# A change to a kernel

A Trainium2 kernel in raw Bass. Each change is traced through the code before it is run; then its result is given, and at the end why.

## The inputs

From the reference program:

~~~python
D_MODEL = 2048
BATCH = 1
SEQ = 256
DEPTH = 1
CHUNK = 64
Q_BLOCK = 128
MIX_WIDTH = D_MODEL
MLA_HEADS = 8
MLA_Q_RANK = 512
MLA_KV_RANK = 256
MLA_NOPE_DIM = 128
MLA_ROPE_DIM = 64
MLA_V_DIM = 128
FOX_HEADS = 8
FOX_HEAD_DIM = 128
D_FF = 5632
MACARON_WEIGHT = 0.5
ROPE_THETA = 10000.0
EPS = 1e-6
N_MOD = 9
FOX_WIDTH = FOX_HEADS * FOX_HEAD_DIM
IN_SIZES = (MLA_Q_RANK, MLA_KV_RANK, MLA_ROPE_DIM, FOX_WIDTH, FOX_WIDTH, FOX_WIDTH, FOX_HEADS)
IN_WIDTH = sum(IN_SIZES)
IN_OFFSETS = tuple(int(v) for v in np.cumsum(IN_SIZES)[:-1])
kernel_name = "hybrid_mla_fox_macaron_adaln_block"
_drawn_inputs = setup_inputs
def setup_inputs(seed: int = 0) -> dict:
    key = jax.random.key(seed)
    ks = jax.random.split(key, 32)
    f32 = jnp.float32
    L, D = DEPTH, D_MODEL
    def w(k, shape, fan_in, mult=1.0):
        return jax.random.normal(k, shape, f32) * (mult * fan_in ** -0.5)
    def gain(k, dim):
        return 1.0 + 0.05 * jax.random.normal(k, (L, dim), f32)
    return {
        "x": jax.random.normal(ks[0], (BATCH, SEQ, D), f32),
        "c": jax.random.normal(ks[1], (BATCH, D), f32),
        "w_ada": w(ks[2], (L, D, N_MOD * D), D, 0.5),
        "b_ada": 0.02 * jax.random.normal(ks[3], (L, N_MOD * D), f32),
        "g_ffn1_pre": gain(ks[4], D),
        "g_ffn1_post": gain(ks[5], D),
        "w1_gate": w(ks[6], (L, D, D_FF), D),
        "w1_up": w(ks[7], (L, D, D_FF), D),
        "w1_down": w(ks[8], (L, D_FF, D), D_FF),
        "g_mix_pre": gain(ks[9], D),
        "g_mix_post": gain(ks[10], D),
        "w_in": w(ks[11], (L, D, IN_WIDTH), D),
        "b_forget": jax.random.uniform(ks[12], (L, FOX_HEADS), f32, 1.0, 4.0),
        "g_q_a": gain(ks[13], MLA_Q_RANK),
        "w_uq": w(ks[14], (L, MLA_Q_RANK, MLA_HEADS * (MLA_NOPE_DIM + MLA_ROPE_DIM)), MLA_Q_RANK),
        "g_kv_a": gain(ks[15], MLA_KV_RANK),
        "w_ukv": w(ks[16], (L, MLA_KV_RANK, MLA_HEADS * (MLA_NOPE_DIM + MLA_V_DIM)), MLA_KV_RANK),
        "w_o": w(ks[17], (L, MIX_WIDTH, D), MIX_WIDTH),
        "g_ffn2_pre": gain(ks[18], D),
        "g_ffn2_post": gain(ks[19], D),
        "w2_gate": w(ks[20], (L, D, D_FF), D),
        "w2_up": w(ks[21], (L, D, D_FF), D),
        "w2_down": w(ks[22], (L, D_FF, D), D_FF),
    }
def setup_inputs(seed=0):
    import zlib
    import numpy as np
    out = dict(_drawn_inputs(seed))
    spreads = {}
    factors = {'g_ffn1_pre': 5.306,
     'g_ffn1_post': 6.992,
     'g_mix_pre': 3.447,
     'g_mix_post': 3.882,
     'g_q_a': 8.0,
     'g_kv_a': 6.447,
     'g_ffn2_pre': 5.647,
     'g_ffn2_post': 8.0}
    for name, (base, spread) in spreads.items():
        noise = np.random.default_rng([zlib.crc32(name.encode()), seed]).standard_normal(out[name].shape)
        drawn = base * np.exp(spread * noise) if base else spread * noise
        out[name] = __import__('jax').numpy.asarray(drawn.astype(out[name].dtype))
    for name, factor in factors.items():
        out[name] = (out[name] * factor).astype(out[name].dtype)
    return out
~~~

## The kernel

This version passes the check below. Parts that the changes do not touch are left out, as marked.

~~~python
from contextlib import ExitStack
import numpy as np
import concourse.bass as bass
from concourse import mybir
F32 = mybir.dt.float32
F32R = mybir.dt.float32r
BF16 = mybir.dt.bfloat16
ALU = mybir.AluOpType
ACT = mybir.ActivationFunctionType
AX_X = mybir.AxisListType.X
P = 128
SEQ = 256
TT = SEQ // P
# ... lines 14 to 23 left out
NB = 512
# ... lines 25 to 30 left out
C_ID, C_TRI, C_ONE = 0, P, 2 * P
# ... lines 32 to 112 left out
def build(nc, A, const, out):
    pl, tp, taken, order = make_plan()
    ctx = ExitStack()
    with ctx:
        def sb(name, shape, dt=F32):
            return ctx.enter_context(nc.sbuf_tensor(name, shape, dt))
        def sem(name):
            return ctx.enter_context(nc.semaphore(name))
# ... lines 121 to 138 left out
        with ExitStack() as mix:
            def mx(name, shape, dt=F32):
                return mix.enter_context(nc.sbuf_tensor(name, shape, dt))
            qa_hi = mx("qa_hi", [P, Q_RANK // P, SEQ], F32R)
            qa_lo = mx("qa_lo", [P, Q_RANK // P, SEQ], F32R)
            ka_hi = mx("ka_hi", [P, KV_RANK // P, SEQ], F32R)
            ka_lo = mx("ka_lo", [P, KV_RANK // P, SEQ], F32R)
            fqk = mx("fqk", [P, 2 * HEADS, SEQ])
            fv = mx("fv", [P, TT, HEADS * P])
            v_mla = mx("v_mla", [P, TT, HEADS * DV])
            qnT = mx("qnT", [P, HEADS, SEQ])
            knT = mx("knT", [P, HEADS, SEQ])
            qrT = mx("qrT", [P, HEADS // 2, SEQ])
            krT = mx("krT", [P, 2, SEQ])
            sel = mx("sel", [P, HEADS, P])
            kpe = mx("kpe", [P, 2, TT, 2 * ROPE])
            sel_b = mx("sel_b", [P, HEADS, P], BF16)
            lf = mx("lf", [P, TT, P])
            cumT = mx("cumT", [P, SEQ], BF16)
        chunk = SEQ
        with ExitStack() as start:
            start_acc = start.enter_context(nc.sbuf_tensor("start_acc", [P, 2, 2, NB], F32))
            start.enter_context(nc.sbuf_tensor("start_gap", [P, 8 * chunk], F32))
            part = [start.enter_context(nc.sbuf_tensor("part0", [P, OPEN_FF, TT, NB], F32))]
            start_raw = start.enter_context(nc.sbuf_tensor("start_raw", [P, START_RING, 2, NB], F32))
            part.append(start.enter_context(nc.sbuf_tensor("part1", [P, OPEN_FF, TT, NB], F32)))
        hid_hi = sb("hid_hi", [P, FF // P, SEQ], F32R)
        hid_lo = sb("hid_lo", [P, FF // P, SEQ], F32R)
        cst = sb("cst", [P, C_ALL])
        msk = sb("msk", [P, 3, P], BF16)
        gather = sb("gather", [P, DB, P])
        col = sb("col", [P, V_ROWS])
        ms = sb("ms", [P, TT])
        total = sb("total", [P, TT])
        eps = sb("eps", [P, 1])
        newton = sb("newton", [P, TT])
        warm = sb("warm", [P, 1])
        rstd = sb("rstd", [P, TT])
        forget = sb("forget", [P, KD, HEADS])
        fz = sb("fz", [P, 5, TT, HEADS])
        nbias = sb("nbias", [P, 2, TT])
        rsum = sb("rsum", [P, 2, TT])
        rinv = sb("rinv", [P, 2, TT])
        ident = cst[:, C_ID:C_ID + P]
        tri = cst[:, C_TRI:C_TRI + P]
        ones = cst[:, C_ONE:C_ONE + P]
        gate_mix = v_mla[:, :, :].rearrange("p t n -> p (t n)")
        q_rope = y[:, :, D - HEADS * ROPE:D]
        gate_ffn = y[:, 1, :]
        prob = y[:, 0, 0:4 * 3 * P].rearrange("p (n k) -> p n k", n=4)
        probT = y[:, 1, 0:2 * 3 * P].rearrange("p (n k) -> p n k", n=2)
        def score_bank(n):
            return pair[1 - n % 4 // 2][:, n % 2, :]
        pair = [ctx.enter_context(nc.psum_tensor(f"pair{i}", [P, TT, NB], F32)) for i in range(2)]
        tps = ctx.enter_context(nc.psum_tensor("tps", [P, 2, NB], F32))
        mps = ctx.enter_context(nc.psum_tensor("mps", [P, 2, NB], F32))
        raw_landed = [sem(f"raw_landed{i}") for i in range(RING)]
        small_landed = sem("small_landed")
        x_landed = sem("x_landed")
        c_landed = sem("c_landed")
        sel_landed = sem("sel_landed")
        sel_ready = sem("sel_ready")
        out_stored = sem("out_stored")
        hi_ready = sem("hi_ready")
        raw_used = sem("raw_used")
        w_used = sem("w_used")
        evac = [sem(f"evac{i}") for i in range(2)]
        t_full = sem("t_full")
        t_taken = {"v": sem("t_taken_v"), "a": sem("t_taken_a")}
        t_hi = sem("t_hi")
        h_ready = sem("h_ready")
        part_ready = sem("part_ready")
        sum_ready = sem("sum_ready")
        mod_ready = sem("mod_ready")
        gate_ready = sem("gate_ready")
        half_used = sem("half_used")
        sq_ready = sem("sq_ready")
        xsq_ready = sem("xsq_ready")
        ms_ready = sem("ms_ready")
        rstd_ready = sem("rstd_ready")
        ref_ready = sem("ref_ready")
        x_ready = sem("x_ready")
# ... lines 221 to 227 stand in the diff
        c_ready = sem("c_ready")
        gain_ready = sem("gain_ready")
        restored = sem("restored")
        turned = sem("turned")
        scaled = {"v": sem("scaled_v"), "a": sem("scaled_a")}
        start_landed = [sem(f"start_landed{i}") for i in range(START_RING)]
        start_used = sem("start_used")
        start_turned = sem("start_turned")
        start_sum = sem("start_sum")
        forget_landed = sem("forget_landed")
        forget_w_landed = sem("forget_w_landed")
        rot_ready = sem("rot_ready")
        fz_v = sem("fz_v")
        fz_a = sem("fz_a")
        cum_full = sem("cum_full")
        cum_ready = sem("cum_ready")
        score_full = sem("score_full")
        nbias_ready = sem("nbias_ready")
        exp_ready = sem("exp_ready")
        prob_ready = sem("prob_ready")
        o_full = sem("o_full")
        ohi_ready = sem("ohi_ready")
        o_ready = sem("o_ready")
        SMALL = 16 * 6
        doubled = [b.r_of(u) for b in pl["uq"] + pl["ukv"] for u in range(b.nw)]
        def landed(r, i=0, per=0):
            extra = sum(q <= r and q % RING == r % RING for q in doubled)
            return 16 * (r // RING + 1 + extra) + (i * (16 * per // RING) if per else 0)
        def plus(n, i, per):
            return n + i * per if per else n
        N_X0, N_Y1, N_X1, N_QA, N_KV, N_YM, N_XM, N_Y2 = 0, 1, 3, 4, 5, 6, 8, 9
        SQ = {N_Y1: 0, N_QA: 8, N_KV: 10, N_YM: 12, N_Y2: 20}
        XSQ = {N_X0: 0, N_X1: 4, N_XM: 8}
        XN = {"ffn1": 0, "mix": DB, "ffn2": 2 * DB}
        HR = {"ffn1": 0, "mix": 8, "qa": 16, "kv": 18, "ffn2": 19}
        TH = {}
        n_th = 0
        for k, n in (("mod1", 8), ("hid1", 2 * FB), ("modmix", 8), ("qa", 2), ("kv", 1), ("mod2", 8), ("hid2", 2 * FB)):
            TH[k] = n_th
            n_th += n
        XB = D // 2
        GATE = {"ffn1": 0, "mix": 1, "ffn2": 2}
        N_ATT = 2 * HEADS
        RUNS = {"gu1": [(b, 1) for b in range(OPEN_FF, FB)], "gu2": [(b, 1) for b in range(1, 6)] + [(6, FB - 6)]}
        def start_weight(w):
            for b in pl["pre"] + pl["gu1"]:
                if w < b.w_end:
                    return b, w - b.w
        FIRST = {"modmix": pl["win"][0], "mod2": pl["gu2"][0]}
        TURNED = {"modmix": 0, "mod2": 4}
        CHUNK0 = {"modmix": 1, "mod2": 2}
        def piece_bank(name, cp):
            if cp in (2, 3):
                return mps[:, cp - 2, :]
            if cp in (4, 5):
                return pair[(FIRST[name].g + 1) % 2][:, cp - 4, :]
            return tps[:, fill_of(name, cp) % 2, :]
        def fill_of(name, cp):
            return tp[name] + (cp if cp < 2 or name == "mod1" else cp - 4)
        def piece_full(name, cp):
            if 2 <= cp < 6:
                return turned, TURNED[name] + cp - 1
            return t_full, fill_of(name, cp) + 1
        def piece_scaled(name, cp):
            who = "va"[cp % 2]
            if 2 <= cp < 6:
                return scaled[who], TURNED[name] // 2 + cp // 2
            return t_taken[who], taken[fill_of(name, cp)][1]
        def by_dve(n):
            return n - sum(k < n for k in BY_PE)
        def partial(v):
            return part[v % OPEN // OPEN_FF][:, v % OPEN_FF]
        block = ctx.enter_context(nc.Block())
        @block.sync
        def _(sp):
            ada = A["w_ada"].rearrange("(p j) (q n) -> p j q n", j=KD, n=NB)
            def load(r, src, n=NB, i=0, per=0, per_w=0):
                if r >= RING:
                    before = r - RING
                    assert not per or order[before:r] == order[before + per:r + per]
# ... lines 308 to 342 left out
            for n in range(KD):
                load_start(n)
                if n == 4:
                    for t in range(TT):
                        sp.dma_start(x[:, t, :], A["x"][t * P:(t + 1) * P, :]).then_inc(x_landed, 16)
# ... lines 348 to 414 left out
        def _(act):
# ... lines 416 to 424 left out
            def square_x(k, n):
                t, c = n // 2, slice(n % 2 * XB, (n % 2 + 1) * XB)
                if k == N_X0:
                    act.wait_ge(x_landed, 16 * TT)
# ... lines 429 to 587 left out
            for f, gu, down in (("1", "gu1", "down1"), ("2", "gu2", "down2")):
# ... lines 589 to 684 left out
                for n in range(1, N_ATT + 6):
                    m = n - 6
                    if m >= 0:
                        act.wait_ge(o_full, m + 1)
                        nc.scalar.activation(h_hi[:, (m + HEADS) % N_ATT, :], mps[:, m % 2, 0:SEQ],
# ... lines 690 to 724 left out
        def _(dve):
# ... lines 726 to 781 left out
            def mod_columns(g):
# ... lines 783 to 785 left out
                nc.vector.tensor_tensor(mod[:, c], mps[:, 0, 0:DB * (end - first)], col[:, c], ALU.add).then_inc(mod_ready, 1)
# ... lines 787 to 835 left out
                                                      a_col[:, k:k + 1], shift[:, k:k + 1], ALU.mult, ALU.add)
                        if k == 0:
                            ins.then_inc(chunk_scaled, 1)
                    ins.then_inc(piece_scaled(name, cp)[0], 1)
                def lo(cp):
                    lo_piece(name, cp, h_hi, h_lo)
                def lo_first():
                    dve.wait_ge(chunk_hi, CHUNK0[name])
                    nc.vector.tensor_tensor(h_lo[:, 0, :], tmp[:, 0, 0:SEQ], h_hi[:, 0, :], ALU.subtract).then_inc(chunk_lo, 1)
                    dve.wait_ge(t_hi, TH[name] + 1)
                    nc.vector.tensor_tensor(h_lo[:, 1, :], tmp[:, 0, SEQ:], h_hi[:, 1, :], ALU.subtract).then_inc(h_ready, 1)
                def weights(u):
                    run(b, start=u, stop=u + 1)
                for h in range(DB - 1):
                    normalise_tile0(h)
                scale(0)
                lo_first()
                normalise_tile0(DB - 1)
                scale(2)
                lo(1)
                lo(2)
                weights(2)
                lo(3)
                scale(4)
                weights(3)
                lo(4)
                weights(4)
                scale(6)
                lo(5)
                weights(5)
                lo(6)
                weights(6)
                lo(7)
                run(b, start=7)
            def gain_columns(v, pre):
                nc.vector.scalar_tensor_tensor(a_col[:], mod[:, (v + 1) * KD:(v + 2) * KD], 1.0,
                                               col[:, pre:pre + KD], ALU.add, ALU.mult)
                dve.drain()
                return mod[:, v * KD:(v + 1) * KD]
            def gate_columns(v, post, weight):
                nc.vector.scalar_tensor_tensor(g_col[:], mod[:, v * KD:(v + 1) * KD], weight,
                                               col[:, post:post + KD], ALU.mult, ALU.mult).then_inc(gate_ready, 1)
            def hidden(b, i=0, per_w=0, per_g=0):
                g = b.g + 1
                dve.wait_ge(evac[b.g % 2], plus(b.g // 2 + 1, i, per_g))
                dve.wait_ge(w_used, plus(b.w_end, i, per_w))
                for t in range(TT):
                    ins = nc.vector.tensor_tensor(s[:, t, :], s[:, t, :], pair[g % 2][:, t, :], ALU.mult)
                ins.then_inc(evac[g % 2], 1)
            def lo_hid(t0, th0, c0, i=0, per_t=0):
                for k in range(2):
                    dve.wait_ge(t_hi, plus(th0 + k + 1, i, per_t))
                    nc.vector.tensor_tensor(hid_lo[:, bass.ds(c0 + 2 * k, 2), :],
                                            tps[:, (t0 + k) % 2, :].rearrange("p (c t) -> p c t", c=2),
                                            hid_hi[:, bass.ds(c0 + 2 * k, 2), :],
                                            ALU.subtract).then_inc(t_taken["v"], 1)
            def evac_y(b, k, blk, gate, gate_fill, tiles=range(TT)):
                dve.wait_ge(t_taken["a"], taken[gate_fill][1])
                c = slice(blk * NB, (blk + 1) * NB)
                for t in tiles:
                    dve.wait_ge(sq_ready, SQ[k] + 2 * blk + t + 1)
                    ins = nc.vector.tensor_tensor(y[:, t, c], pair[b.g % 2][:, t, :], gate[:, c], ALU.mult)
                if t == TT - 1:
                    ins.then_inc(evac[b.g % 2], 1)
            def branch_end(b, k, gate, gate_fill, following=None):
                dve.wait_ge(t_taken["a"], taken[gate_fill][1])
                last = slice((DB - 1) * NB, DB * NB)
                for t in range(TT):
                    of_t = slice(t, t + 1)
                    power(k + t, D, DB, of_t)
                    ins = nc.vector.tensor_tensor(y[:, t, last], pair[b.g % 2][:, t, :], gate[:, last], ALU.mult)
                    if t == TT - 1:
                        ins.then_inc(evac[b.g % 2], 1)
                    refine(k + t, of_t)
                    width = XB if following is not None or t == 0 else NB
                    for h in range(D // width):
                        c = slice(h * width, (h + 1) * width)
                        nc.vector.scalar_tensor_tensor(x[:, t, c], y[:, t, c], rstd[:, of_t], x[:, t, c],
                                                       ALU.mult, ALU.add).then_inc(x_ready, 1)
                    if following is not None:
# ... lines 916 to 921 stand in the diff
            def small_tiles():
                dve.wait_ge(small_landed, SMALL)
                nc.vector.tensor_copy(msk[:, 0, :], ident)
                for q in range(DB):
                    nc.vector.tensor_reduce(gather[:, q, 32 * q:32 * q + 32], ident.rearrange("p (g i) -> p i g", i=32), AX_X, ALU.add)
                nc.vector.tensor_scalar(msk[:, 1:3, :], y[:, 0, 2 * P:4 * P].rearrange("p (m q) -> p m q", m=2),
                                        -1.0, None, ALU.mult)
                dve.wait_ge(cols_full, 1)
                nc.vector.tensor_copy(col[:], mps[:, 1, 0:V_ROWS]).then_inc(setup, 1)
                dve.wait_ge(setup, 1)
            for n in range(KD):
                if n in BY_PE:
                    continue
                if n == 5:
                    small_tiles()
                if n == 9:
                    power(N_X0, D, 2)
                if n == 11:
                    refine(N_X0)
                start_ada(n)
            def quarter_columns(e):
                dve.wait_ge(start_sum, e + 1)
                k = slice(DB * e, DB * (e + 1))
                of = lambda v: v[:, 0:2 * KD].rearrange("p (v k) -> p v k", v=2)[:, :, k]
                if e == 0:
                    sums = mps[:, 0, :].rearrange("p (v k n) -> p v k n", v=2, k=DB)[:, :, :, 0]
                else:
                    sums = ada_sum[:, :].rearrange("p (v k) -> p v k", v=2)
                    for v in range(2):
                        nc.vector.tensor_reduce(ada_sum[:, v * DB:(v + 1) * DB],
                                                mps[:, v, :].rearrange("p (c k) -> p c k", c=DB), AX_X, ALU.add)
                    dve.drain()
                nc.vector.tensor_tensor(of(mod), sums, of(col), ALU.add)
                dve.drain()
                nc.vector.scalar_tensor_tensor(a_col[:, k], mod[:, KD:2 * KD][:, k], 1.0,
                                               col[:, G_PRE["ffn1"]:G_PRE["ffn1"] + KD][:, k],
                                               ALU.add, ALU.mult).then_inc(gain_ready, 1)
                dve.drain()
            quarter_columns(0)
            for kind, n in woven(WOVEN):
                if kind == "A":
                    start_ada(KD + n)
                    continue
                turn, place = divmod(n, 2 * OPEN)
                if place == 1 and turn:
                    quarter_columns(turn)
                lo_unit(pre, n)
                if place == 1 and turn:
                    lo_piece("mod1", 2 * turn, h_hi, h_lo)
                    lo_piece("mod1", 2 * turn + 1, h_hi, h_lo)
                if turn == 0 and place < 2:
                    lo_piece("mod1", place, h_hi, h_lo)
            quarter_columns(3)
            run(pl["gu1"][0], stop=1)
            lo_piece("mod1", 6, h_hi, h_lo)
            lo_piece("mod1", 7, h_hi, h_lo)
            for n, b in enumerate(pl["gu1"][:OPEN_FF]):
                run(b, {3: lambda: hidden(pl["gu1"][n - 1])} if n else None, start=0 if n else 1)
                if n:
                    lo_hid(tp["hid1"] + 2 * (n - 1), TH["hid1"] + 2 * (n - 1), 4 * (n - 1))
            for f, gu, down in (("1", "gu1", "down1"), ("2", "gu2", "down2")):
                first, th = pl[gu][0], TH["hid" + f]
                pre_v = 0 if f == "1" else 6
                if f == "2":
                    power(N_XM, D, 2)
                    refine(N_XM)
                    modulate("mod2", shift, first)
                for start, count in RUNS[gu]:
                    before, b, at = pl[gu][start - 1], pl[gu][start], 2 * (start - 1)
                    with dve.Fori(0, count) as i:
                        def last_block():
                            hidden(before, i, 16, 1)
                        def last_hidden():
                            lo_hid(tp["hid" + f] + at, th + at, (i + (start - 1)) * 4, i, 2)
                        run(b, {4: last_block, 7: last_hidden}, i, len(b.seq), 16)
                b0, last = pl[down][0], pl[gu][-1]
                dve.drain()
                mod_columns(0 if f == "1" else 4)
                dve.drain()
                gate_columns(pre_v + 2, G_POST["ffn" + f], 0.5)
# ... lines 1002 to 1065 left out
                def before_unit(n, u):
# ... lines 1067 to 1110 left out
                    if (n, u) == (6, 3):
                        dve.wait_ge(cum_full, 1)
                        whole, left = tmp[:, 0, 0:SEQ], tmp[:, 0, SEQ:2 * SEQ]
                        nc.vector.tensor_copy(whole, mps[:, 1, 0:SEQ])
# ... lines 1115 to 1146 left out
                for n in range(N_ATT + 6):
# ... lines 1148 to 1169 left out
                    if 0 <= m < N_ATT:
                        o = (m + HEADS) % N_ATT
                        dve.wait_ge(ohi_ready, m + 1)
                        nc.vector.tensor_tensor(h_lo[:, o, :], mps[:, m % 2, 0:SEQ], h_hi[:, o, :],
# ... lines 1174 to 1188 left out
        def _(pe):
# ... lines 1190 to 1227 left out
            def turned_unit(b, u, rhs_hi, rhs_lo, k0, g, first, last):
                w, r = b.w + u, b.r_of(u)
                pe.wait_ge(raw_used, r + 1)
                for kk in range(2):
                    hi, lo = rhs_hi[:, k0 + kk, :], rhs_lo[:, k0 + kk, :]
                    for c in range(NB // P):
                        o = pair[g % 2][:, c // 2, c % 2 * SEQ:(c % 2 + 1) * SEQ]
                        at = slice(c * P, (c + 1) * P)
                        wh, wl = w_hi[:, w % HI_RING, kk, at], w_lo[:, r % RING, kk, at]
                        nc.tensor.matmul(o, wh, hi, start=first and kk == 0 and c % 2 == 0, stop=False,
                                         skip_group_check=True)
                        nc.tensor.matmul(o, wh, lo, start=False, stop=False, skip_group_check=True)
                        ins = nc.tensor.matmul(o, wl, hi, start=False, stop=last and kk == 1, skip_group_check=True)
                ins.then_inc(w_used, 1)
            def skewed_units(b, lhs_hi, lhs_lo, chunk_of, i=0, per=0):
                for t in range(TT):
                    for u in range(b.nw - 4, b.nw):
                        if t == 0:
                            pe.wait_ge(raw_used, plus(b.r_of(u) + 1, i, per))
                        ins = tile_products(b, u, t, lhs_hi, lhs_lo, chunk_of(u), b.g, False, u == b.nw - 1)
                        if t:
                            ins.then_inc(w_used, 1)
                    if t == 0:
                        ins.then_inc(half_used, 1)
            def bank_free(g, i=0, per_g=0):
                if per_g or g >= 2:
                    pe.wait_ge(evac[g % 2], plus(g // 2, i, per_g))
            def fill_free(n):
                if n >= 2:
                    who, count = taken[n - 2]
                    pe.wait_ge(t_taken[who], count)
            def transposes(n, parts, free=True):
                if free:
                    fill_free(n)
                for k, src in enumerate(parts):
                    rows = src.shape[1]
                    ins = nc.tensor.transpose(tps[0:rows, n % 2, k * P:(k + 1) * P], src, ident)
                ins.then_inc(t_full, 1)
            def turn_x(n, k, cp):
                if cp % 2 == 0:
                    pe.wait_ge(xn_ready, k + 1 + cp // 2)
                    pe.wait_ge(xn_ready_a, k + 1 + cp // 2)
                transposes(n + cp, [y[:, t, c * P:(c + 1) * P] for c in (2 * cp, 2 * cp + 1) for t in range(TT)])
            def turn_ahead(name, k, u, m):
                for cp in ((0, 1, 2, 3), (4, 5), (6, 7))[u] if u < 3 else ():
                    if not 2 <= cp < 6:
                        turn_x(fill_of(name, cp) - cp, k, cp)
                        continue
                    if cp % 2 == 0:
                        pe.wait_ge(xn_ready, k + 1 + cp // 2)
                        pe.wait_ge(xn_ready_a, k + 1 + cp // 2)
                    if cp == 2:
                        pe.wait_ge(mod_ready, m)
                    if cp == 4:
                        bank_free(FIRST[name].g + 1)
                    parts = [y[:, t, c * P:(c + 1) * P] for c in (2 * cp, 2 * cp + 1) for t in range(TT)]
                    for n, src in enumerate(parts):
                        ins = nc.tensor.transpose(piece_bank(name, cp)[:, n * P:(n + 1) * P], src, ident)
                    ins.then_inc(turned, 1)
            def turn_s(n, free=True):
                for k in range(2):
                    transposes(n + k, [s[:, t, c * P:(c + 1) * P] for c in (2 * k, 2 * k + 1) for t in range(TT)], free)
            def start_tile(tile, j, first, last):
                column = ones[:, 0:1] if j is None else c_col[:, 1, j:j + 1]
                for k in range(2 * DB):
                    c = slice((k % 4) * P, (k % 4 + 1) * P)
                    ins = nc.tensor.matmul(mps[:, 0, k * WIDE:(k + 1) * WIDE], tile[:, k // 4, c],
                                           column.to_broadcast([P, WIDE]),
                                           start=first and k == 0, stop=last, skip_group_check=True)
                return ins
            def start_columns(e):
                pe.wait_ge(start_used, by_dve(KD * (e + 1)))
                if e == 0:
                    start_tile(start_acc[:, 0], None, False, True).then_inc(start_sum, 1)
                    return
                pe.wait_ge(gain_ready, e)
                for k in range(2 * DB):
                    c = slice((k % 4) * P, (k % 4 + 1) * P)
                    ins = nc.tensor.transpose(mps[:, k // 4, c], start_acc[:, e % 2, k // 4, c], ident)
                ins.then_inc(start_sum, 1)
# ... lines 1308 to 1313 stand in the diff
            def sum_columns(g):
                first, end, base = GROUPS[g]
                pe.wait_ge(part_ready, end - GROUPS[0][0])
                if g:
                    pe.wait_ge(mod_ready, g)
                rows = part_sum[:, 4 * DB * base:4 * DB * (base + end - first)].rearrange("p (k q) -> p k q", q=DB)
                for q in range(DB):
                    ins = nc.tensor.matmul(mps[:, 0, 0:DB * (end - first)], gather[:, q, :], rows[:, :, q],
                                           start=q == 0, stop=q == DB - 1)
                ins.then_inc(sum_ready, 1)
            def gate_rows(name, t0):
                pe.wait_ge(gate_ready, GATE[name] + 1)
                for j in range(DB):
                    transposes(t0 + j, [g_col[:, k:k + 1].to_broadcast([P, P]) for k in range(4 * j, 4 * j + 4)])
            def gate_up(b, i=0, per=0, per_w=0, per_g=0, ready=None, after=None, ahead=None):
                for u in range(16):
                    if ahead is not None:
                        ahead(u)
                    g = b.g + u // 8
                    if u % 8 == 0:
                        bank_free(g, i, per_g)
                    if ready is not None and u == 0:
                        first_unit(b, "mod2")
                        continue
                    if ready is not None and u < 8:
                        pe.wait_ge(h_ready, ready + u + 1)
# ... lines 1340 to 1354 stand in the diff
            start_turn(13)
            keep_warm(6)
            start_columns(0)
            keep_warm(16)
            for v in range(4 * OPEN):
                turn, at = v // OPEN, v % OPEN
                if turn == 0:
                    bank_free(v)
                else:
                    pe.wait_ge(restored, v - OPEN + 1)
                for half in range(2):
                    b, u = start_weight(2 * v + half)
                    if at == 0:
                        pe.wait_ge(h_ready, HR["ffn1"] + 2 * turn + half + 1)
                    unit(b, u, h_hi, h_lo, 4 * turn + 2 * half, v, turn == 0 and half == 0, half == 1, added=turn > 0)
                if turn < 3 and at == 1:
                    for cp in (2 * turn + 2, 2 * turn + 3):
                        turn_x(tp["mod1"], XN["ffn1"], cp)
                if turn < 3 and at == OPEN - 2:
                    start_columns(turn + 1)
                if turn == 3 and at % 2 == 0 and at:
                    pe.wait_ge(evac[1], v // 2)
                    turn_s(tp["hid1"] + at - 2)
            for f, gu, down in (("1", "gu1", "down1"), ("2", "gu2", "down2")):
                first, t0 = pl[gu][0], tp["hid" + f]
                by_v = sum(who == "v" for who, _ in taken[:t0])
                if f == "2":
                    pe.wait_ge(mod_ready, 4)
                    keep_warm(66)
                    gate_up(first, ready=HR["ffn2"], ahead=lambda u: turn_ahead("mod2", XN["ffn2"], u, 4))
                pe.wait_ge(t_taken["a"], taken[t0 - 1][1])
                for start, count in RUNS[gu]:
                    before, b, at = pl[gu][start - 1], pl[gu][start], 2 * (start - 1)
                    with pe.Fori(0, count) as i:
                        def turn_last():
                            pe.wait_ge(evac[(before.g + 1) % 2], (before.g + 1) // 2 + 1 + i)
                            pe.wait_ge(t_taken["v"], by_v + at + i * 2)
                            turn_s(t0 + at, False)
                        gate_up(b, i, len(b.seq), 16, 1, after=turn_last)
                    if start == (FB - 4 if f == "1" else 5):
                        sum_columns(0 if f == "1" else 4)
                last = pl[gu][-1]
                gate_rows("ffn" + f, tp["gate" + f])
                pe.wait_ge(evac[(last.g + 1) % 2], (last.g + 1) // 2 + 1)
                turn_s(tp["hidlast" + f])
                who, count = taken[tp["hidlast" + f] + 1]
                for n, b in enumerate(pl[down]):
                    bank_free(b.g)
                    for u in range(18 if n == DB - 1 else 22):
                        if n == 0 and u == 20:
                            pe.wait_ge(t_taken[who], count)
                        if f == "1" and n in (1, 3) and u == 6:
                            sum_columns(n // 2 + 1)
                        unit(b, u, hid_hi, hid_lo, 2 * u, b.g, u == 0, u == 21)
                    if n == DB - 1:
                        skewed_units(b, hid_hi, hid_lo, lambda u: 2 * u)
                if f == "2":
                    break
                win = pl["win"]
                pe.wait_ge(mod_ready, 3)
                keep_warm(66)
                for n, b in enumerate(win):
                    bank_free(b.g)
                    for u in range(8):
                        if n == 0:
                            turn_ahead("modmix", XN["mix"], u, 3)
                            if u == 0:
                                first_unit(b, "modmix")
                                continue
                            pe.wait_ge(h_ready, HR["mix"] + u + 1)
                        if 2 <= n <= 5:
                            turned_unit(b, u, h_hi, h_lo, 2 * u, b.g, u == 0, u == 7)
                        else:
                            unit(b, u, h_hi, h_lo, 2 * u, b.g, u == 0, u == 7,
                                 n=KV_RANK + ROPE + HEADS if n == 1 else NB)
                        if n and u == (7 if n <= 3 else 5):
                            prev = win[n - 1]
                            if n <= 2:
                                pe.wait_ge(evac[prev.g % 2], prev.g // 2 + 1)
                            if n == 1:
# ... lines 1435 to 1443 left out
                            if n == 5:
                                pe.wait_ge(fz_v, 3)
                                nc.tensor.matmul(mps[:, 1, 0:P], lf[:, 0, :], tri, start=True, stop=True)
                                nc.tensor.matmul(mps[:, 1, P:SEQ], lf[:, 0, :], ones, start=True, stop=False)
                                nc.tensor.matmul(mps[:, 1, P:SEQ], lf[:, 1, :], tri, start=False,
# ... lines 1449 to 1494 left out
                def outputs(m):
# ... lines 1496 to 1504 left out
                    o = mps[:, m % 2, :]
# ... lines 1506 to 1591 left out
~~~

## The check

Each version is built for the chip and then run in the instruction-level simulator with its race detector on. The run must end, and the outputs must be finite and agree with the reference within bounds. A version can fail by a data race, a semaphore race, a deadlock, NaN or inf, wrong values, a read of memory that it has not written, or a refusal by the build. The simulator fills memory that was never written with NaN and refuses most reads of bytes that still belong to an earlier tile. The race detector takes semaphore waits and drains, with what follows from them, as order. Queue order serves between TensorE's matmuls and transposes, except in the row-tile case below; on another engine it does not order a compute instruction's write after an earlier compute instruction's read, whatever the distance. It also counts as data races, when nothing orders them, two engines on one PSUM bank and 32-partition quadrant, reads included; two matmuls from different row tiles of one tiling mode into one bank and quadrant; and two Pool instructions in which different Q7 cores both read or both write the same 16 partitions, the cores being counted from each operand's start partition. A wait on an engine's compute instruction covers its earlier compute instructions. Most reads of SBUF or PSUM bytes last written under another tensor's name are refused, padding included.

## Change 1, to the kernel above

~~~diff
--- before.py
+++ after.py
@@ -221,7 +221,9 @@
         xn_ready = sem("xn_ready")
         xn_ready_a = sem("xn_ready_a")
         cols_full = sem("cols_full")
+        blank = y[:, 1, 0:P]
         setup = sem("setup")
+        blank_ready = sem("blank_ready")
         chunk_scaled = sem("chunk_scaled")
         chunk_hi = sem("chunk_hi")
         chunk_lo = sem("chunk_lo")
@@ -916,6 +918,7 @@
                         lo_unit(following, t)
             pre = pl["pre"][0]
             nc.vector.memset(eps[:], EPS)
+            nc.vector.memset(blank, 0.0).then_inc(blank_ready, 1)
             nc.vector.memset(gather[:], 0.0)
             dve.drain()
             dve.wait_ge(c_ready, 1)
@@ -1308,6 +1311,9 @@
             def start_turn(n):
                 pe.wait_ge(start_landed[n % START_RING], 16 * (n // START_RING + 1))
                 start_tile(start_raw[:, n % START_RING], n, n == BY_PE[0], False).then_inc(start_turned, 1)
+            def warm_up(n, tile):
+                for k in range(n):
+                    nc.tensor.matmul(mps[:, 1, (2 + k % 2) * P:(3 + k % 2) * P], tile, tile, start=True, stop=True)
             def keep_warm(n):
                 for k in range(n):
                     nc.tensor.transpose(mps[:, 1, k % 4 * P:(k % 4 + 1) * P], ident, ident)
@@ -1340,15 +1346,24 @@
                     unit(b, u, h_hi, h_lo, 2 * (u % 8), g, u % 8 == 0, u % 8 == 7, i, per, per_w)
                     if after is not None and u == 2:
                         after()
+            pe.wait_ge(blank_ready, 1)
+            warm_up(28, blank)
             pe.wait_ge(c_ready, 1)
             start_turn(1)
+            warm_up(8, blank)
             start_turn(3)
             pe.wait_ge(small_landed, SMALL)
             nc.tensor.transpose(mps[:, 1, 0:P], y[:, 0, 0:P], ident)
             rest = V_ROWS - P
             nc.tensor.transpose(mps[:, 1, P:V_ROWS], y[0:rest, 0, P:2 * P], cst[0:rest, 0:rest]).then_inc(cols_full, 1)
             pe.wait_ge(setup, 1)
+            warm_up(16, ident)
+            pe.wait_ge(start_landed[4], 16)
+            warm_up(12, ident)
+            pe.wait_ge(x_landed, 16 * TT)
+            warm_up(8, ident)
             start_turn(7)
+            warm_up(6, ident)
             start_turn(10)
             turn_x(tp["mod1"], XN["ffn1"], 0)
             turn_x(tp["mod1"], XN["ffn1"], 1)
~~~

### Trace

1. Hunks in order.
 - Hunk 1: names `blank = y[:, 1, 0:P]` and adds the semaphore `blank_ready`.
 - Hunk 2: DVE memset of `blank` to 0.0 with an increment, placed before `gather`'s memset and the drain.
 - Hunk 3: `warm_up(n, tile)` writes `mps[:, 1, 256:384]` and `mps[:, 1, 384:512]` alternately with 128-column matmuls, start and stop both True.
 - Hunk 4: PE start-up gains `wait_ge(blank_ready, 1)`, 28 and 8 matmuls on `blank`, then 16, 12, 8 and 6 on `ident`, with waits `start_landed[4] >= 16` and `x_landed >= 32`.

2. Legality of `blank`. `y` is sliced in `q_rope` and `gate_ffn` before the semaphores, so the name exists at hunk 1. Its allocation lies in left-out lines 121 to 138. The passing code transposes `y[:, t, c*P:(c+1)*P]` against the F32 `ident` and multiplies into `y`, so a 128-by-128 SBUF slice of it is a usable TensorE operand. `lhsT` and `rhs` are both [128, 128], giving output [128, 128], 512 bytes per partition inside one 2 KiB bank. No tensor is allocated, so space does not grow. Legal.

3. First use of `blank`: is it written before it is read? The writer is `nc.vector.memset(blank, 0.0).then_inc(blank_ready, 1)`; the reader follows `pe.wait_ge(blank_ready, 1)`. Only one increment exists, and it sits on the memset itself. All 128 columns on all partitions are written under the name `y`. No NaN reaches PE.

4. Does a load write the same bytes? The printed consumers of small data in `y` are `y[:, 0, 0:P]`, `y[0:rest, 0, P:2 * P]` and `y[:, 0, 2 * P:4 * P]`, all in tile 0, while `blank` is tile 1. The six small loads are in left-out lines, but no printed start-up consumer reads tile 1 as loaded data. No overlap is shown.

5. Does a later writer of `y[:, 1, 0:128]` race with the PE reads? The last reads of `blank` are `warm_up(8, blank)`, before `start_turn(3)`. The later PE transpose carries `.then_inc(cols_full, 1)`, and a wait on it covers earlier PE instructions. DVE runs `dve.wait_ge(cols_full, 1)` in `small_tiles` at n = 5, while `refine(N_X0)` comes at n = 11. Normalised x can be formed only after that refine, so DVE writes of `y` follow the reads. ACT writes of normalised x need `rstd`, which DVE produces after the same wait, so they inherit the order.

6. What about `square_x` on ACT, which waits on `x_landed` for N_X0? Its destination is left out. If it were scratch in `y[:, t, c]`, its t = 0 parts would also cover `y[:, 0, 0:512]`. There PE's transposes end at `cols_full`, so a passing program would have to order that write behind them, and the t = 1 parts come through the same function. With another destination there is no conflict. The printed lines show no racing write; a small uncertainty remains.

7. Same-engine order on DVE: the blank memset and a later DVE write of `y` have `dve.drain()` between them. Closed.

8. PSUM bank of `warm_up`. `mps` is [P, 2, 512] F32, so index 1 is a whole bank. `start_turn` accumulates in `mps[:, 0, ...]`, the other bank. The Trainium skill's PSUM page says that a start flag clears has_written bits over the 2 KiB bank written, and that bank only, so none of the 78 added matmuls clears bits of the sum in bank 0.

9. Does the start flag spoil the small columns in bank 1? The 36 blank matmuls come first, and the two transposes then write `mps[:, 1, 0:V_ROWS]` afresh; nothing accumulates there. The `ident` warm-ups start after `pe.wait_ge(setup, 1)`. `setup` is on the DVE copy `col[:] <- mps[:, 1, 0:V_ROWS]`, which is the only printed non-PE access to that bank in this phase. So no two engines share the bank, and `col` is already taken. All matmuls use the full 128 rows, so no row-tile clash arises. This closes on `.then_inc(setup, 1)`.

10. The next readers of bank 1: `quarter_columns(e)` for e >= 1 reads `mps[:, v, :]` after `start_sum`, which follows PE transposes rewriting all 512 columns. Quarter 0 reads bank 0 only. The warm-up values (zeros, or identity blocks) reach no result.

11. Is `ident` loaded? PE passed `wait_ge(small_landed, SMALL)` earlier, and its transpose already uses `ident`. Yes.

12. The wait `start_landed[4] >= 16`. The list has START_RING entries, set in left-out lines; START_RING >= 5 is needed for index 4 and cannot be read off. With such a ring, load 4 takes slot 4 and is that semaphore's first load, worth 16. A later load into the slot must follow load 4's use, whose user needs the data landed, so the first 16 come only from load 4 and no mixture can satisfy the wait. The threshold is monotonic and shares nothing with `start_turn`'s own waits.

13. Could the new waits deadlock? With a ring of at least 5, load 4 has no predecessor in its slot. The x loads are issued right after `load_start(4)`, before load 5. Neither needs `start_turn(7)`, which is what PE delays. DVE needs PE's `cols_full` at n = 5; PE emits it after waiting only for `blank_ready`, `c_ready`, landed chunks 1 and 3, and the small loads. `blank_ready` comes before DVE's own `wait_ge(c_ready, 1)`, so there is no cycle. Then `setup` comes from DVE, chunk 4 and x arrive by DMA, and PE proceeds to 7.

14. `x_landed >= 32`: TT = 2 DMAs of 16 each, so only full completion of both meets it. ACT waits on the same total. Another waiter does not consume a count.

15. Group checks: each `warm_up` matmul opens and closes its own group, and the open group in bank 0 was issued with `skip_group_check=True`. Nothing is left pending in bank 1.

16. Weighing. No certain fault appears. The riskiest new access is PE reading `y[:, 1, 0:P]`, against later writers of `y`; it closes on `dve.wait_ge(cols_full, 1)`, with the ACT scratch of step 6 and the ring size of step 12 as residual unknowns. The bank-1 matmuls close on `pe.wait_ge(setup, 1)`. The forecast is a pass.

Verdict before the run: it passes the check (chance of passing: 90 in 100).

### Result

The version passed the check. It also gave the right result on a Trainium2 chip.

## Why change 1 passed

A near version failed with a semaphore race:

~~~text
SemaphoreRace: PE (I-7617) waits for semaphore $109 x_landed >= 16, which can be met by SP (I-57) (incremented it to 16) and also by SP (I-58) (incremented it to 32): on hardware the wait may pass after either.
~~~

From that version to this one:

~~~diff
--- before.py
+++ after.py
@@ -1359,5 +1359,5 @@
             pe.wait_ge(setup, 1)
             warm_up(16, ident)
-            pe.wait_ge(x_landed, 16)
+            pe.wait_ge(start_landed[4], 16)
             warm_up(12, ident)
             pe.wait_ge(x_landed, 16 * TT)
~~~

The weakest place is the pair of waits in PE's start-up. `x` arrives by one DMA per tile, `sp.dma_start(x[:, t, :], ...).then_inc(x_landed, 16)`, TT = 2 of them, with no printed wait between. The near version waited for `x_landed >= 16`. Its message names both increments, I-57 to 16 and I-58 to 32, and says that the wait "may pass after either". The rule is in the message and agrees with the Trainium skill's DMA page: a DMA's 16 engine increments land independently, so two DMAs in flight on one semaphore can fill an intermediate count together.

The passing version replaces that line with `pe.wait_ge(start_landed[4], 16)`. The semaphore belongs to one ring slot, and `start_turn` takes the n-th load's threshold as `16 * (n // START_RING + 1)`, which is 16 for n = 4 in a ring of at least five. A second load into the slot would follow that load's use, so the likely only source of the first 16 is load 4; the loader's body is left out. The remaining `pe.wait_ge(x_landed, 16 * TT)` asks for 32, which needs both DMAs in full.

The matmuls between the waits read only `ident`, so the rejected wait guarded no data there. The near version on a chip: not run.

The trace in hindsight. The forecast was right. Steps 12 and 14 decided it: they ask of each new wait which increments can meet it, the question on which the near version failed. The added matmuls recount to 28 + 8 + 16 + 12 + 8 + 6 = 78, of which 36 read `blank`. In step 9, "All matmuls use the full 128 rows" is unsupported for the neighbouring transpose of `y[0:rest, 0, P:2 * P]`, since V_ROWS is not printed. Steps 2, 4, 6 and 12 lean on left-out lines: the allocation of `y`, the small loads, the destination of `square_x`, the ring size. The pass settles those doubts for the simulator; the correct chip result shows no harm there.

To carry over. When a new wait is added on a semaphore that several DMAs raise without a wait between them, check that its threshold is the full total of those in flight, or wait on a semaphore that only one in-flight DMA raises.
